# A change to a kernel

A Trainium2 kernel in raw Bass. Each change is traced through the code before it is run; then its result is given, and at the end why.

## The inputs

From the reference program:

~~~python
D_MODEL = 1024
BATCH = 1
SEQ = 256
DEPTH = 1
DEC_BATCH = 1
DEC_SEQ = 2048
PAST_LEN = 512
GRID_W = 64
H_RET = 4
HD_RET = 128
W_RET = H_RET * HD_RET
H_ML = 4
HD_ML = 128
W_ML = H_ML * HD_ML
MIX_W = W_RET + W_ML
N_DIR = 2
IN_COLS = 4 * W_RET + 4 * W_ML + 2 * N_DIR * H_ML
D_FF = 4 * D_MODEL
CHUNK = 128
CONV_W = 3
EPS = 1e-6
ROPE_BASE = 10000.0
F32 = jnp.float32
kernel_name = 'bidir_retention_mlstm_hybrid_dit_step'
_drawn_inputs = setup_inputs
def setup_inputs(seed: int = 0) -> dict:
    key = jax.random.key(seed)
    ks = jax.random.split(key, 26)
    def nrm(k, shape, s):
        return jax.random.normal(k, shape, F32) * s
    hidx = jnp.arange(H_RET, dtype=F32)
    gam = 1.0 - 2.0 ** (-5.0 - hidx)
    base_logit = jnp.log(gam) - jnp.log1p(-gam)
    f_bias = jnp.linspace(3.0, 6.0, H_ML, dtype=F32)
    i_b = nrm(ks[16], (DEPTH, N_DIR, 1, H_ML), 0.1)
    f_b = f_bias + nrm(ks[17], (DEPTH, N_DIR, 1, H_ML), 0.1)
    return {
        'x_prompt': nrm(ks[0], (BATCH, SEQ, D_MODEL), 1.0),
        'x_sample': nrm(ks[1], (DEC_BATCH, DEC_SEQ, D_MODEL), 1.0),
        'state_ret': nrm(ks[2], (DEC_BATCH, DEPTH, N_DIR, H_RET, HD_RET, HD_RET), 0.5),
        'state_mlstm_C': nrm(ks[3], (DEC_BATCH, DEPTH, N_DIR, H_ML, HD_ML, HD_ML), 0.5),
        'state_mlstm_n': nrm(ks[4], (DEC_BATCH, DEPTH, N_DIR, H_ML, HD_ML), 0.5),
        'state_mlstm_m': nrm(ks[5], (DEC_BATCH, DEPTH, N_DIR, H_ML), 0.5),
        'c': nrm(ks[6], (DEC_BATCH, D_MODEL), 1.0),
        'c_ctx': nrm(ks[7], (D_MODEL,), 1.0),
        'w_ada': nrm(ks[8], (DEPTH, D_MODEL, 6 * D_MODEL), 0.5 * D_MODEL ** -0.5),
        'b_ada': nrm(ks[9], (DEPTH, 6 * D_MODEL), 0.1),
        'norm1_g': 1.0 + nrm(ks[10], (DEPTH, D_MODEL), 0.05),
        'norm2_g': 1.0 + nrm(ks[11], (DEPTH, D_MODEL), 0.05),
        'w_in': nrm(ks[12], (DEPTH, D_MODEL, IN_COLS), D_MODEL ** -0.5),
        'conv_w': nrm(ks[13], (DEPTH, CONV_W, 2 * W_ML), CONV_W ** -0.5),
        'ret_decay_logit': base_logit + nrm(ks[14], (DEPTH, N_DIR, H_RET), 0.1),
        'mlstm_gate_bias': jnp.concatenate([i_b, f_b], axis=2),
        'ret_gn_g': 1.0 + nrm(ks[18], (DEPTH, W_RET), 0.05),
        'mlstm_gn_g': 1.0 + nrm(ks[19], (DEPTH, W_ML), 0.05),
        'w_out': nrm(ks[20], (DEPTH, MIX_W, D_MODEL), MIX_W ** -0.5),
        'w_ff1': nrm(ks[21], (DEPTH, D_MODEL, D_FF), D_MODEL ** -0.5),
        'w_ff2': nrm(ks[22], (DEPTH, D_FF, D_MODEL), D_FF ** -0.5),
        'final_g': 1.0 + nrm(ks[23], (D_MODEL,), 0.05),
    }
def setup_inputs(seed=0):
    import zlib
    import numpy as np
    out = dict(_drawn_inputs(seed))
    spreads = {}
    factors = {'state_ret': 4.597,
     'state_mlstm_C': 4.732,
     'state_mlstm_n': 8.0,
     'state_mlstm_m': 8.0,
     'ret_gn_g': 8.0,
     'mlstm_gn_g': 8.0,
     'norm2_g': 4.447}
    for name, (base, spread) in spreads.items():
        noise = np.random.default_rng([zlib.crc32(name.encode()), seed]).standard_normal(out[name].shape)
        drawn = base * np.exp(spread * noise) if base else spread * noise
        out[name] = __import__('jax').numpy.asarray(drawn.astype(out[name].dtype))
    for name, factor in factors.items():
        out[name] = (out[name] * factor).astype(out[name].dtype)
    return out
~~~

## The kernel

This version passes the check below. Parts that the changes do not touch are left out, as marked.

~~~python
from contextlib import ExitStack
import concourse.bass as bass
from concourse import mybir
# ... lines 4 to 9 stand in the diff
KT = D // P
HEADS = 4
HD = 128
W = HEADS * HD
AUG = HD + 1
CTX = 256
LAT = 2048
CTX_TILES = CTX // P
TILES = (CTX + LAT) // P
PAIRS = TILES // 2
TOKENS = CTX + LAT
FF = 4 * D
FF_CHUNKS = FF // P
BLK = 512
MOD = 6 * D
EPS = 1e-6
# ... lines 26 to 28 left out
ROWS = 8
FAR = 1e30
def over_tiles(engine, body):
    for j in range(2):
        body(0, j, 0)
    with engine.Fori(1, PAIRS) as pair:
        for j in range(2):
            body(pair, j, 1)
def build(nc, a, out):
    with ExitStack() as ctx:
        def dram(name, shape):
            return nc.dram_tensor(name, shape, F32).ap()
        s = {
            "mod": dram("mod_rows", [2, MOD]),
            "qkv": dram("qkv_rows", [TOKENS, 4 * W]),
            "mqk": dram("mqk_rows", [TOKENS + 4, 2 * W]),
            "mqk2": dram("conv_rows", [TOKENS, 2 * W]),
            "gate": dram("gate_rows_out", [TOKENS, D]),
            "rows": dram("scalar_rows", [5 * ROWS, TOKENS]),
            "mdec": dram("backward_decays", [TILES, HEADS]),
# ... lines 49 to 55 stand in the diff
            def sb(name, shape):
                return c2.enter_context(nc.sbuf_tensor(name, shape, F32))
            keep = {
                "ident": ident,
                "grows": sb("grows", [P, TOKENS]),
                "mret": sb("mret", [P, HEADS, P]),
                "qdec": sb("qdec", [P, 2, HEADS, P]),
# ... lines 63 to 67 left out
            gate_rows(nc, a, s, keep, out)
            backward_scan(nc, a, s, keep, out)
            forward_scan(nc, a, s, keep, out)
        keep = {"ident": ident}
        output(nc, a, s, keep)
        mlp(nc, a, s, keep, out)
class Scope:
# ... lines 75 to 82 stand in the diff
        self.sems.append(self.nc.alloc_semaphore(name=f"{self.name}_{name}"))
        return self.sems[-1]
# ... lines 85 to 90 stand in the diff
    with ExitStack() as ctx:
        m = Scope(nc, ctx, "mod")
        cond = m.sb("cond", [P, 2, KT])
        sig = m.sb("sig", [P, 2, KT])
        act_c = m.sb("act", [P, 2, KT])
        w = m.sb("w", [P, RING, KT, BLK])
        bias = m.sb("bias", [2, RING, BLK])
        row = m.sb("row", [2, 2, BLK])
        acc = m.ps("acc", [P, 2, BLK])
        cond_loaded, sig_done, silu_done = m.sem("cond_loaded"), m.sem("sig_done"), m.sem("silu_done")
        w_loaded = [m.sem(f"w_loaded{j}") for j in range(RING)]
        product, row_ready = m.sem("product"), m.sem("row_ready")
        row_stored = [m.sem(f"row_stored{j}") for j in range(2)]
        ident_loaded = m.sem("ident_loaded")
        w_ada = a["w_ada"][0].rearrange("(p k) n -> p k n", k=KT)
        block = ctx.enter_context(nc.Block())
# ... lines 107 to 113 left out
        def _(sp):
            sp.dma_start(cond[:, 0, :], a["c_ctx"].rearrange("(p k) -> p k", k=KT)).then_inc(cond_loaded, 16)
            sp.dma_start(cond[:, 1, :], a["c"][0].rearrange("(p k) -> p k", k=KT)).then_inc(cond_loaded, 16)
            sp.dma_start(keep["ident"][:, :], a["ident"]).then_inc(ident_loaded, 16)
            def load(r, j):
                n = r * RING + j
                if not (isinstance(r, int) and r == 0):
                    sp.wait_ge(row_ready, n - RING + 1)
                sp.dma_start(w[:, j, :, :], w_ada[:, :, bass.ts(n, BLK)]).then_inc(w_loaded[j], 16)
                sp.dma_start(bias[:, j, :], a["b_ada"][0:1, bass.ts(n, BLK)].to_broadcast([2, BLK])
                             ).then_inc(w_loaded[j], 16)
            over_blocks(sp, load)
            sp.wait_ge(ident_loaded, 16)
        @block.scalar
        def _(act):
            act.wait_ge(cond_loaded, 32)
            act.activation(sig[:, :, :], cond[:, :, :], ACT.Sigmoid).then_inc(sig_done, 1)
        @block.tensor
        def _(pe):
            pe.wait_ge(silu_done, 1)
            def multiply(r, j):
                n = r * RING + j
                pe.wait_ge(w_loaded[j], 32 * (r + 1))
                if not (isinstance(r, int) and n < 2):
                    pe.wait_ge(row_ready, n - 1)
                for k in range(KT):
                    last = pe.matmul(acc[0:2, j % 2, :], act_c[:, :, k], w[:, j, k, :], start=(k == 0), stop=(k == KT - 1))
                last.then_inc(product, 1)
            over_blocks(pe, multiply)
        @block.vector
        def _(dve):
            dve.wait_ge(sig_done, 1)
            dve.tensor_tensor(act_c[:, :, :], cond[:, :, :], sig[:, :, :], ALU.mult).then_inc(silu_done, 1)
            def add_bias(r, j):
                n = r * RING + j
                dve.wait_ge(product, n + 1)
                if not (isinstance(r, int) and n < 2):
                    dve.wait_ge(row_stored[j % 2], 16 * (2 * r + j // 2))
                dve.tensor_tensor(row[:, j % 2, :], acc[0:2, j % 2, :], bias[:, j, :], ALU.add).then_inc(row_ready, 1)
            over_blocks(dve, add_bias)
        @block.gpsimd
        def _(pool):
            def store(r, j):
                n = r * RING + j
                pool.wait_ge(row_ready, n + 1)
                pool.dma_start(s["mod"][:, bass.ts(n, BLK)], row[:, j % 2, :]).then_inc(row_stored[j % 2], 16)
            over_blocks(pool, store)
            for j in range(2):
                pool.wait_ge(row_stored[j], 16 * NB // 2)
# ... lines 163 to 167 left out
def projection(nc, a, s, keep):
    NB = 8
    ident = keep["ident"]
    with ExitStack() as ctx:
# ... lines 172 to 177 left out
        hT = m.sb("hT", [P, 2, KT, P])
# ... lines 179 to 183 left out
        scale = m.sb("scale", [P, D])
        rope = m.sb("rope", [P, 2, 2, HD // 2])
        turn = m.sb("turn", [P, 2, HEADS, HD // 2])
        junk = m.sb("junk", [P, D])
        ssq = m.sb("ssq", [P, 2])
        mean = m.sb("mean", [P, 2])
        rstd = m.sb("rstd", [P, 2])
        power = m.sb("power", [P, 1])
        zrow = m.sb("zrow", [4, 2 * W])
        acc = m.ps("acc", [P, 4, BLK])
        tps = m.ps("tps", [P, KT, P])
        gps = m.ps("gps", [P, BLK])
        w_loaded = [m.sem(f"w_loaded{n}") for n in range(NB)]
        wg_loaded, gb_loaded = m.sem("wg_loaded"), m.sem("gb_loaded")
        gb_zero, wg_zero, wg_ready = m.sem("gb_zero"), m.sem("wg_zero"), m.sem("wg_ready")
        mod_loaded, gnorm_loaded = m.sem("mod_loaded"), m.sem("gnorm_loaded")
        scale_ready = m.sem("scale_ready")
        x_loaded = [m.sem(f"x_loaded{j}") for j in range(2)]
        ssq_ready, mean_ready, rstd_ready = m.sem("ssq_ready"), m.sem("mean_ready"), m.sem("rstd_ready")
        scaled, h_ready = m.sem("scaled"), m.sem("h_ready")
        transposed, hT_ready = m.sem("transposed"), m.sem("hT_ready")
        product, gate_product = m.sem("product"), m.sem("gate_product")
# ... lines 206 to 212 left out
        power_ready = m.sem("power_ready")
        block = ctx.enter_context(nc.Block())
# ... lines 215 to 218 left out
            def load(pair, j, seq):
                t = 2 * pair + j
                if seq == 1:
                    sp.wait_ge(transposed, t - 1)
                src = a["x_sample"][0, bass.ts(t - CTX_TILES, P), :] if seq else a["x_prompt"][0, bass.ts(t, P), :]
                sp.dma_start(x[:, j, :], src).then_inc(x_loaded[j], 16)
                if seq:
                    sp.wait_ge(staged[1], t - 1)
                    sp.dma_start(rope[:, j, :, :], a["rope"][bass.ts(t - CTX_TILES, P), :, :]).then_inc(x_loaded[j], 16)
# ... lines 228 to 423 left out
def gate_rows(nc, a, s, keep, out):
    G = 64
# ... lines 426 to 435 left out
        final = m.sb("final", [G, 4, TILES, P])
# ... lines 437 to 449 left out
        block = ctx.enter_context(nc.Block())
# ... lines 451 to 459 left out
        def _(sp):
            sp.dma_start(logit[:, :], a["ret_decay_logit"].rearrange("o d h -> o (d h)").to_broadcast([P, 8])
                         ).then_inc(loaded, 16)
            sp.dma_start(shapes[:, :, :], a["shapes"]).then_inc(loaded, 16)
            sp.dma_start(cols[:, :], a["cols"]).then_inc(loaded, 16)
            sp.wait_ge(m_zero, 1)
            for d in range(2):
                sp.dma_start(m_in[32 * d:32 * d + 4, CTX_TILES:CTX_TILES + 1],
                             a["state_mlstm_m"][0, 0, d, :].rearrange("(h o) -> h o", o=1)).then_inc(m_loaded, 16)
# ... lines 469 to 562 left out
        def _(pool):
            pool.memset(m_in[:, :], 0.0).then_inc(m_zero, 1)
            pool.wait_ge(dve_step, DV_FINAL + 3 + 5)
            for kind, src in ((U, ping), (EN, pong), (WE, cum_b), (MX, logi), (WI, logf)):
                for d in range(2):
                    at = kind * ROWS + 4 * d
                    pool.dma_start(s["rows"][at:at + 4, :], src[32 * d:32 * d + 4, :, :].rearrange("p c t -> p (c t)")
                                   ).then_inc(stored, 16)
            for d in range(2):
                pool.dma_start(out["m"][0, 0, d, :].rearrange("(h o) -> h o", o=1), m_ctx[32 * d:32 * d + 4, :]
                               ).then_inc(stored, 16)
            pool.dma_start(s["mdec"].rearrange("c (h o) -> h c o", o=1), logf[32:36, :, 0:1], allow_slow_non_contiguous=True
                           ).then_inc(stored, 16)
            pool.wait_ge(stored, 13 * 16)
# ... lines 577 to 594 left out
        at = slice(W + h * AUG, W + (h + 1) * AUG)
        last = dve.scalar_tensor_tensor(out=new[:, at], in0=old[:, at], scalar=mdec(h),
                                        in1=kv_ml(h), op0=ALU.mult, op1=ALU.add)
# ... lines 598 to 626 left out
        block = ctx.enter_context(nc.Block())
# ... lines 628 to 660 left out
        def _(act):
            def silu(pair, j, seq):
                r = 2 * pair + j
                act.wait_ge(conv_sum, r + 1)
                if seq:
                    act.wait_ge(q_ready, r - 1)
                act.activation(sig[:, j, :], xs[:, j, 1, :], ACT.Sigmoid).then_inc(sig_ready, 1)
            over_tiles(act, silu)
# ... lines 669 to 754 left out
def forward_scan(nc, a, s, keep, out):
    ident = keep["ident"]
    with ExitStack() as ctx:
# ... lines 758 to 780 left out
        mean = m.sb("mean", [P, 8])
        var = m.sb("var", [P, 8])
        rstd = m.sb("rstd", [P, 8])
        power = m.sb("power", [P, 8])
# ... lines 785 to 802 left out
        squared, normed, y_ready = m.sem("squared"), m.sem("normed"), m.sem("y_ready")
        y_stored = [m.sem(f"y_stored{j}") for j in range(2)]
        zeroed, cached, ctx_stored = m.sem("zeroed"), m.sem("cached"), m.sem("ctx_stored")
        power_ready = m.sem("power_ready")
        block = ctx.enter_context(nc.Block())
# ... lines 808 to 867 left out
        def _(pe):
            def chunk_step(pair, j, seq):
# ... lines 870 to 896 left out
                for d in range(2):
                    for h in range(HEADS):
                        at = slice(W + h * AUG, W + (h + 1) * AUG)
                        pe.matmul(num(d, h), aml[:, d, h, :], v1[:, j, h, :], start=True, stop=False)
                        last = pe.matmul(num(d, h), mlq(d, h), (state if d == 0 else bst)[:, j, at],
# ... lines 902 to 905 left out
                for h in range(HEADS):
                    at = slice(h * HD, (h + 1) * HD)
                    pe.matmul(sc[:, 0, at], kret[:, at], qkv[:, j, 2, at], start=True, stop=True)
                for h in range(HEADS):
                    last = pe.matmul(kvm(h), kml[:, h * HD:(h + 1) * HD], v1[:, j, h, :], start=True, stop=True)
# ... lines 911 to 913 left out
        def _(dve):
# ... lines 915 to 917 left out
            def chunk_step(pair, j, seq):
# ... lines 919 to 924 left out
                for d in range(2):
                    for h in range(HEADS):
                        last = dve.scalar_tensor_tensor(out=wts[:, d, h, :], in0=wide[:, j, 0, 4 * d + h, :],
# ... lines 928 to 941 left out
                for d in range(2):
                    last = dve.tensor_tensor(aml[:, d, :, :], sc[:, 1, :].rearrange("p (h t) -> p h t", h=HEADS),
# ... lines 944 to 957 left out
                for d, dst in ((0, o[:, HEADS:2 * HEADS, :]), (1, hb[:, :, :])):
                    last = dve.tensor_tensor(dst.rearrange("p (b g) e -> p b g e", g=2), head_sum(d),
                                             den2[:, 4 * d:4 * d + 4].rearrange("p (b g o) -> p b g o", g=2, o=1)
                                             .to_broadcast([P, 2, 2, HD]), ALU.mult)
                last.then_inc(h_part, 1)
                dve.wait_ge(h_part, c + 1)
                dve.tensor_tensor(o[:, HEADS:2 * HEADS, :], o[:, HEADS:2 * HEADS, :], hb[:, :, :], ALU.add).then_inc(o_ready, 1)
# ... lines 965 to 972 left out
                dve.tensor_reduce(mean[:, :], o[:, :, :], AX_X, ALU.add).then_inc(norm_step, 1)
                dve.wait_ge(norm_step, 5 * c + 1)
                dve.tensor_scalar(mean[:, :], mean[:, :], 1.0 / HD, None, ALU.mult).then_inc(norm_step, 1)
                dve.wait_ge(norm_step, 5 * c + 2)
                wide_mean = mean[:, :].rearrange("p (h o) -> p h o", o=1).to_broadcast([P, 2 * HEADS, HD])
                dve.tensor_tensor(o[:, :, :], o[:, :, :], wide_mean, ALU.subtract).then_inc(centred, 1)
                dve.wait_ge(squared, c + 1)
                dve.wait_ge(centred, c + 1)
                dve.tensor_reduce(var[:, :], y[:, j, :].rearrange("p (h e) -> p h e", e=HD), AX_X, ALU.add).then_inc(norm_step, 1)
                dve.wait_ge(norm_step, 5 * c + 3)
                dve.tensor_scalar(var[:, :], var[:, :], 1.0 / HD, EPS, ALU.mult, ALU.add).then_inc(norm_step, 1)
                dve.wait_ge(norm_step, 5 * c + 5)
                wide_std = rstd[:, :].rearrange("p (h o) -> p h o", o=1).to_broadcast([P, 2 * HEADS, HD])
                dve.tensor_tensor(y[:, j, :].rearrange("p (h e) -> p h e", e=HD), o[:, :, :], wide_std, ALU.mult).then_inc(normed, 1)
                dve.wait_ge(normed, c + 1)
                dve.tensor_tensor(y[:, j, :], y[:, j, :], gate[:, j, :], ALU.mult).then_inc(y_ready, 1)
            over_tiles(dve, chunk_step)
        @block.gpsimd
        def _(pool):
            for j in range(2):
                last = pool.memset(v1[:, j, :, HD:AUG], 1.0)
            last.then_inc(ones_ready, 1)
            pool.memset(power[:, :], -0.5).then_inc(power_ready, 1)
            pool.wait_ge(power_ready, 1)
            def chunk_step(pair, j, seq):
# ... lines 998 to 1000 left out
                pool.tensor_tensor(kret[:, :].rearrange("p (h e) -> p h e", h=HEADS),
                                   qkv[:, j, 1, :].rearrange("p (h e) -> p h e", h=HEADS),
                                   keep["kdec"][:, 0:4].rearrange("p (h o) -> p h o", o=1).to_broadcast([P, HEADS, HD]),
                                   ALU.mult).then_inc(kret_ready, 1)
                pool.wait_ge(cols_ready, c + 1)
                pool.tensor_tensor(kml[:, :].rearrange("p (h e) -> p h e", h=HEADS),
                                   qk[:, j, W:2 * W].rearrange("p (h e) -> p h e", h=HEADS),
                                   cols[:, WE, 0:4].rearrange("p (h o) -> p h o", o=1).to_broadcast([P, HEADS, HD]),
                                   ALU.mult).then_inc(kml_ready, 1)
                pool.wait_ge(norm_step, 5 * c + 4)
                pool.tensor_tensor(rstd[:, :], var[:, :], power[:, :], ALU.pow).then_inc(norm_step, 1)
                pool.wait_ge(y_ready, c + 1)
                pool.dma_start(s["y"][bass.ts(c, P), :], y[:, j, :]).then_inc(y_stored[j], 16)
            over_tiles(pool, chunk_step)
            for j in range(2):
                pool.wait_ge(y_stored[j], 16 * PAIRS)
def output(nc, a, s, keep):
# ... lines 1018 to 1030 stand in the diff
        gain = m.sb("gain", [P, D])
        junk = m.sb("junk", [P, D])
        ssq = m.sb("ssq", [P, 2])
        rstd = m.sb("rstd", [P, 2])
        mean = m.sb("mean", [P, 2])
        power = m.sb("power", [P, 1])
# ... lines 1037 to 1045 stand in the diff
        x1_stored = [m.sem(f"x1_stored{j}") for j in range(2)]
        hT_stored = [m.sem(f"hT_stored{j}") for j in range(2)]
        power_ready = m.sem("power_ready")
        block = ctx.enter_context(nc.Block())
        @block.sync
        def _(sp):
            def load(pair, j, seq):
                t = 2 * pair + j
                if seq:
                    sp.wait_ge(x1_ready, t - 1)
                sp.dma_start(y[:, j, :], s["y"][bass.ts(t, P), :]).then_inc(loaded[j], 16)
                src = a["x_sample"][0, bass.ts(t - CTX_TILES, P), :] if seq else a["x_prompt"][0, bass.ts(t, P), :]
                sp.dma_start(x[:, j, :], src).then_inc(loaded[j], 16)
            for j in range(2):
# ... lines 1060 to 1066 stand in the diff
                                 ).then_inc(mod_loaded, 16)
            sp.dma_start(gain[:, :], a["norm2_g"].to_broadcast([P, D])).then_inc(mod_loaded, 16)
            with sp.Fori(1, PAIRS) as pair:
                for j in range(2):
                    load(pair, j, 1)
        @block.scalar
        def _(act):
            def tile_step(pair, j, seq):
# ... lines 1075 to 1117 stand in the diff
                                         op0=ALU.add, op1=ALU.mult).then_inc(scale_ready, 1)
# ... lines 1119 to 1125 stand in the diff
                dve.tensor_tensor(x1[:, j, :], acc[:, j, :, :].rearrange("p n c -> p (n c)"), g1[:, seq, :], ALU.mult
                                  ).then_inc(gated, 1)
                dve.wait_ge(gated, t + 1)
                dve.wait_ge(loaded[j], 32 * (pair + 1))
                dve.tensor_tensor(x1[:, j, :], x1[:, j, :], x[:, j, :], ALU.add).then_inc(x1_ready, 1)
                dve.wait_ge(ssq_ready, t + 1)
                dve.tensor_scalar(mean[:, j:j + 1], ssq[:, j:j + 1], 1.0 / D, EPS, ALU.mult, ALU.add).then_inc(rstd_step, 1)
                dve.wait_ge(rstd_step, 2 * t + 2)
                if seq:
                    dve.wait_ge(h_T, t - 1)
                dve.scalar_tensor_tensor(out=h[:, j, :], in0=x1[:, j, :], scalar=rstd[:, j:j + 1], in1=scale[:, seq, :],
# ... lines 1137 to 1142 stand in the diff
            pool.memset(power[:, :], -0.5).then_inc(power_ready, 1)
            pool.wait_ge(power_ready, 1)
            def store(pair, j, seq):
                t = 2 * pair + j
                pool.wait_ge(x1_ready, t + 1)
# ... lines 1148 to 1325 stand in the diff
        "b_ada", "norm1_g", "norm2_g", "w_in", "conv_w", "ret_decay_logit", "mlstm_gate_bias", "ret_gn_g", "mlstm_gn_g",
        "w_out", "w_ff1", "w_ff2", "final_g"]
_OUTS = [("y_p", (1, 256, 1024)), ("y_s", (1, 2048, 1024)), ("ret", (1, 1, 2, 4, 128, 128)), ("C", (1, 1, 2, 4, 128, 128)),
         ("n", (1, 1, 2, 4, 128)), ("m", (1, 1, 2, 4))]
def shape_constants():
    import numpy as np
    i = np.arange(128, dtype=np.float32)
# ... lines 1333 to 1337 left out
    rows = np.arange(2048, dtype=np.float32) // 64
    grid_cols = np.arange(2048, dtype=np.float32) % 64
# ... lines 1340 to 1359 left out
~~~

## The check

Each version is built for the chip and then run in the instruction-level simulator with its race detector on. The run must end, and the outputs must be finite and agree with the reference within bounds. A version can fail by a data race, a semaphore race, a deadlock, NaN or inf, wrong values, a read of memory that it has not written, or a refusal by the build. The simulator fills memory that was never written with NaN and refuses most reads of bytes that still belong to an earlier tile.

## Change 1, to the kernel above

~~~diff
--- before.py
+++ after.py
@@ -4,6 +4,7 @@
 ALU = mybir.AluOpType
 ACT = mybir.ActivationFunctionType
 F32 = mybir.dt.float32
+F32R = mybir.dt.float32r
 AX_X = mybir.AxisListType.X
 P = 128
 D = 1024
@@ -49,7 +50,7 @@
             "bst": dram("backward_states", [TILES, P, STATE]),
             "y": dram("mixed_rows", [TOKENS, D]),
             "x1": dram("residual_rows", [TOKENS, D]),
-            "h2T": dram("mlp_in", [P, KT, TOKENS]),
+            "h2T": dram("mlp_in", [P, 2, KT, TOKENS]),
         }
         ident = ctx.enter_context(nc.sbuf_tensor("ident", [P, P], F32))
         with ExitStack() as c2:
@@ -75,8 +76,8 @@
     def __init__(self, nc, ctx, name):
         self.nc, self.ctx, self.name, self.sems = nc, ctx, name, []
         ctx.callback(self.close)
-    def sb(self, name, shape):
-        return self.ctx.enter_context(self.nc.sbuf_tensor(f"{self.name}_{name}", shape, F32))
+    def sb(self, name, shape, dtype=F32):
+        return self.ctx.enter_context(self.nc.sbuf_tensor(f"{self.name}_{name}", shape, dtype))
     def ps(self, name, shape):
         return self.ctx.enter_context(self.nc.psum_tensor(f"{self.name}_{name}", shape, F32))
     def sem(self, name):
@@ -85,6 +86,12 @@
     def close(self):
         self.nc.clear_and_free_semaphores(self.sems)
         self.nc.all_engine_barrier()
+def product(pe, acc, n, left, right):
+    for k in range(n):
+        pe.matmul(acc, left(1, k), right(0, k), start=(k == 0), stop=False)
+        pe.matmul(acc, left(0, k), right(1, k), start=False, stop=False)
+        last = pe.matmul(acc, left(0, k), right(0, k), start=False, stop=(k == n - 1))
+    return last
 def modulation(nc, a, s, keep):
     NB = MOD // BLK
     RING = 4
@@ -1018,13 +1025,14 @@
     ident = keep["ident"]
     with ExitStack() as ctx:
         m = Scope(nc, ctx, "out")
-        w = m.sb("w", [P, KT, D])
+        w = m.sb("w", [P, 2, KT, D], F32R)
+        raw = m.sb("raw", [P, KT, BLK])
         y = m.sb("y", [P, 2, D])
         x = m.sb("x", [P, 2, D])
-        yT = m.sb("yT", [P, 2, KT, P])
+        yT = m.sb("yT", [P, 2, 2, KT, P], F32R)
         x1 = m.sb("x1", [P, 2, D])
         h = m.sb("h", [P, 2, D])
-        hT = m.sb("hT", [P, 2, KT, P])
+        hT = m.sb("hT", [P, 2, 2, KT, P], F32R)
         g1 = m.sb("g1", [P, 2, D])
         shift = m.sb("shift", [P, 2, D])
         scale = m.sb("scale", [P, 2, D])
@@ -1037,9 +1045,10 @@
         yT_ps = m.ps("yT_ps", [P, KT, P])
         hT_ps = m.ps("hT_ps", [P, KT, P])
         acc = m.ps("acc", [P, 2, 2, BLK])
+        w_hi, w_lo, yT_lo, hT_lo = m.sem("w_hi"), m.sem("w_lo"), m.sem("yT_lo"), m.sem("hT_lo")
         w_loaded, mod_loaded, scale_ready = m.sem("w_loaded"), m.sem("mod_loaded"), m.sem("scale_ready")
         loaded = [m.sem(f"loaded{j}") for j in range(2)]
-        y_T, yT_ready, product = m.sem("y_T"), m.sem("yT_ready"), m.sem("product")
+        y_T, yT_ready, product_done = m.sem("y_T"), m.sem("yT_ready"), m.sem("product_done")
         gated, x1_ready, ssq_ready = m.sem("gated"), m.sem("x1_ready"), m.sem("ssq_ready")
         rstd_step, scaled, h_ready = m.sem("rstd_step"), m.sem("scaled"), m.sem("h_ready")
         h_T, hT_ready = m.sem("h_T"), m.sem("hT_ready")
@@ -1060,7 +1069,8 @@
                 load(0, j, 0)
             w_out = a["w_out"][0].rearrange("(k p) n -> p k n", p=P)
             for n in range(2):
-                sp.dma_start(w[:, :, n * BLK:(n + 1) * BLK], w_out[:, :, n * BLK:(n + 1) * BLK]).then_inc(w_loaded, 16)
+                sp.wait_ge(w_lo, n)
+                sp.dma_start(raw[:, :, :], w_out[:, :, n * BLK:(n + 1) * BLK]).then_inc(w_loaded, 16)
             for seq in range(2):
                 for dst, at in ((g1, 2), (shift, 3), (scale, 4)):
                     sp.dma_start(dst[:, seq, :], s["mod"][seq:seq + 1, at * D:(at + 1) * D].to_broadcast([P, D])
@@ -1075,43 +1085,49 @@
                 t = 2 * pair + j
                 act.wait_ge(y_T, t + 1)
                 if seq:
-                    act.wait_ge(product, t - 1)
-                act.activation(yT[:, j, :, :], yT_ps[:, :, :], ACT.Copy).then_inc(yT_ready, 1)
+                    act.wait_ge(product_done, t - 1)
+                act.activation(yT[:, j, 0, :, :], yT_ps[:, :, :], ACT.Copy).then_inc(yT_ready, 1)
                 act.wait_ge(x1_ready, t + 1)
                 act.wait_ge(ssq_ready, t)
                 if seq:
                     act.wait_ge(rstd_step, 2 * (t - 1))
                 act.activation(junk[:, :], x1[:, j, :], ACT.Square, accum_out=ssq[:, j:j + 1]).then_inc(ssq_ready, 1)
                 act.wait_ge(h_T, t + 1)
-                act.wait_ge(hT_stored[j], 16 * pair)
-                act.activation(hT[:, j, :, :], hT_ps[:, :, :], ACT.Copy).then_inc(hT_ready, 1)
+                act.wait_ge(hT_stored[j], 32 * pair)
+                act.activation(hT[:, j, 0, :, :], hT_ps[:, :, :], ACT.Copy).then_inc(hT_ready, 1)
+            for n in range(2):
+                act.wait_ge(w_loaded, 16 * (n + 1))
+                act.activation(w[:, 0, :, n * BLK:(n + 1) * BLK], raw[:, :, :], ACT.Copy).then_inc(w_hi, 1)
             over_tiles(act, tile_step)
         @block.tensor
         def _(pe):
-            pe.wait_ge(w_loaded, 32)
+            pe.wait_ge(w_lo, 2)
             def tile_step(pair, j, seq):
                 t = 2 * pair + j
                 pe.wait_ge(loaded[j], 32 * (pair + 1))
-                pe.wait_ge(yT_ready, t)
+                pe.wait_ge(yT_lo, t)
                 for k in range(KT):
                     last = pe.transpose(yT_ps[:, k, :], y[:, j, k * P:(k + 1) * P], ident[:, :])
                 last.then_inc(y_T, 1)
-                pe.wait_ge(yT_ready, t + 1)
+                pe.wait_ge(yT_lo, t + 1)
                 if seq:
                     pe.wait_ge(gated, t - 1)
                 for n in range(2):
-                    for k in range(KT):
-                        last = pe.matmul(acc[:, j, n, :], yT[:, j, k, :], w[:, k, n * BLK:(n + 1) * BLK],
-                                         start=(k == 0), stop=(k == KT - 1))
-                last.then_inc(product, 1)
+                    last = product(pe, acc[:, j, n, :], KT, lambda part, k: yT[:, j, part, k, :],
+                                   lambda part, k: w[:, part, k, n * BLK:(n + 1) * BLK])
+                last.then_inc(product_done, 1)
                 pe.wait_ge(h_ready, t + 1)
-                pe.wait_ge(hT_ready, t)
+                pe.wait_ge(hT_lo, t)
                 for k in range(KT):
                     last = pe.transpose(hT_ps[:, k, :], h[:, j, k * P:(k + 1) * P], ident[:, :])
                 last.then_inc(h_T, 1)
             over_tiles(pe, tile_step)
         @block.vector
         def _(dve):
+            for n in range(2):
+                dve.wait_ge(w_hi, n + 1)
+                at = slice(n * BLK, (n + 1) * BLK)
+                dve.tensor_tensor(w[:, 1, :, at], raw[:, :, :], w[:, 0, :, at].bitcast(F32), ALU.subtract).then_inc(w_lo, 1)
             dve.wait_ge(mod_loaded, 7 * 16)
             for seq in range(2):
                 dve.scalar_tensor_tensor(out=scale[:, seq, :], in0=scale[:, seq, :], scalar=1.0, in1=gain[:, :],
@@ -1119,7 +1135,10 @@
             dve.wait_ge(scale_ready, 2)
             def tile_step(pair, j, seq):
                 t = 2 * pair + j
-                dve.wait_ge(product, t + 1)
+                dve.wait_ge(yT_ready, t + 1)
+                dve.tensor_tensor(yT[:, j, 1, :, :], yT_ps[:, :, :], yT[:, j, 0, :, :].bitcast(F32), ALU.subtract
+                                  ).then_inc(yT_lo, 1)
+                dve.wait_ge(product_done, t + 1)
                 dve.wait_ge(x1_stored[j], 16 * pair)
                 if seq:
                     dve.wait_ge(h_ready, t - 1)
@@ -1137,6 +1156,9 @@
                                          op0=ALU.mult, op1=ALU.mult).then_inc(scaled, 1)
                 dve.wait_ge(scaled, t + 1)
                 dve.tensor_tensor(h[:, j, :], h[:, j, :], shift[:, seq, :], ALU.add).then_inc(h_ready, 1)
+                dve.wait_ge(hT_ready, t + 1)
+                dve.tensor_tensor(hT[:, j, 1, :, :], hT_ps[:, :, :], hT[:, j, 0, :, :].bitcast(F32), ALU.subtract
+                                  ).then_inc(hT_lo, 1)
             over_tiles(dve, tile_step)
         @block.gpsimd
         def _(pool):
@@ -1148,178 +1170,228 @@
                 pool.dma_start(s["x1"][bass.ts(t, P), :], x1[:, j, :]).then_inc(x1_stored[j], 16)
                 pool.wait_ge(rstd_step, 2 * t + 1)
                 pool.tensor_tensor(rstd[:, j:j + 1], mean[:, j:j + 1], power[:, 0:1], ALU.pow).then_inc(rstd_step, 1)
-                pool.wait_ge(hT_ready, t + 1)
-                pool.dma_start(s["h2T"][:, :, bass.ts(t, P)], hT[:, j, :, :]).then_inc(hT_stored[j], 16)
+                pool.wait_ge(hT_lo, t + 1)
+                for part in range(2):
+                    pool.dma_start(s["h2T"][:, part, :, bass.ts(t, P)], hT[:, j, part, :, :].bitcast(F32)).then_inc(hT_stored[j], 16)
             over_tiles(pool, store)
             for j in range(2):
                 pool.wait_ge(x1_stored[j], 16 * PAIRS)
-                pool.wait_ge(hT_stored[j], 16 * PAIRS)
+                pool.wait_ge(hT_stored[j], 32 * PAIRS)
 def mlp(nc, a, s, keep, out):
-    BLOCKS = [(at, min(BLK, TOKENS - at)) for at in range(0, TOKENS, BLK)]
-    NBL = len(BLOCKS)
+    HALF = TILES // 2
+    HT = HALF * P
+    BLOCKS = 3
+    SIZE = HT // BLOCKS
+    PB = SIZE // P
+    CHUNK_PAIRS = FF_CHUNKS // 2
     with ExitStack() as ctx:
         m = Scope(nc, ctx, "mlp")
-        hT = m.sb("hT", [P, KT, TOKENS])
-        total = m.sb("total", [P, TILES, D])
-        w1 = m.sb("w1", [P, 2, KT, P])
-        w2 = m.sb("w2", [P, 2, D])
-        fT = m.sb("fT", [P, 2, TOKENS])
-        up = m.ps("up", [P, 2, BLK])
+        hT = m.sb("hT", [P, 2, KT, HT], F32R)
+        total = m.sb("total", [P, HALF, D])
+        raw1 = m.sb("raw1", [P, 2, KT, P])
+        raw2 = m.sb("raw2", [P, 2, D])
+        w1 = m.sb("w1", [P, 2, 2, KT, P], F32R)
+        w2 = m.sb("w2", [P, 2, 2, D], F32R)
+        rel = m.sb("rel", [P, 2, SIZE])
+        sq = m.sb("sq", [P, 2, SIZE])
+        fT = m.sb("fT", [P, 2, 2, HT], F32R)
+        x1 = m.sb("x1", [P, 2, D])
+        g2 = m.sb("g2", [P, 2, D])
+        gain = m.sb("gain", [P, D])
+        ssq = m.sb("ssq", [P, 2])
+        mean = m.sb("mean", [P, 2])
+        rstd = m.sb("rstd", [P, 2])
+        power = m.sb("power", [P, 1])
+        up = m.ps("up", [P, BLOCKS, BLK])
         down = m.ps("down", [P, 4, BLK])
-        hT_loaded = [m.sem(f"hT_loaded{i}") for i in range(NBL)]
+        hT_loaded = [m.sem(f"hT_loaded{i}") for i in range(BLOCKS)]
         w_loaded = [m.sem(f"w_loaded{j}") for j in range(2)]
-        total_zero = m.sem("total_zero")
-        up_done, relu_done, squared = m.sem("up_done"), m.sem("relu_done"), m.sem("squared")
+        w_hi, w_lo = m.sem("w_hi"), m.sem("w_lo")
+        up_done, relu_done, sq_ready, f_hi, f_lo = (m.sem(n) for n in ("up_done", "relu_done", "sq_ready", "f_hi", "f_lo"))
         down_done, added = m.sem("down_done"), m.sem("added")
+        g2_loaded, gain_loaded, power_ready = m.sem("g2_loaded"), m.sem("gain_loaded"), m.sem("power_ready")
+        gated, x2_ready, ssq_ready = m.sem("gated"), m.sem("x2_ready"), m.sem("ssq_ready")
+        mean_ready, rstd_ready, y_ready = m.sem("mean_ready"), m.sem("rstd_ready"), m.sem("y_ready")
+        x1_loaded = [m.sem(f"x1_loaded{j}") for j in range(2)]
+        y_stored = [m.sem(f"y_stored{j}") for j in range(2)]
         w_ff1 = a["w_ff1"][0].rearrange("(k p) f -> p k f", p=P)
         w_ff2 = a["w_ff2"][0]
-        matmuls = ctx.enter_context(ExitStack())
-        block = matmuls.enter_context(nc.Block())
-        def bank(j, i):
-            return (NBL * j + i) % 2
-        def over_chunks(engine, body):
+        block = ctx.enter_context(nc.Block())
+        def down_bank(j, t, n):
+            return (2 * HALF * j + 2 * t + n) % 4
+        def over_chunks(engine, half, body):
+            lead = half * CHUNK_PAIRS
             for j in range(2):
-                body(0, j)
-            with engine.Fori(1, FF_CHUNKS // 2) as pair:
+                body(lead, j, half)
+            with engine.Fori(lead + 1, lead + CHUNK_PAIRS) as pair:
                 for j in range(2):
-                    body(pair, j)
+                    body(pair, j, half)
         @block.sync
         def _(sp):
-            def load(pair, j):
+            def load_w(pair, j, half):
                 f = 2 * pair + j
-                if not isinstance(pair, int):
-                    sp.wait_ge(down_done, 2 * TILES * (f - 1))
-                sp.dma_start(w1[:, j, :, :], w_ff1[:, :, bass.ts(f, P)]).then_inc(w_loaded[j], 16)
-                sp.dma_start(w2[:, j, :], w_ff2[bass.ts(f, P), :]).then_inc(w_loaded[j], 16)
-            load(0, 0)
-            for i, (at, size) in enumerate(BLOCKS):
-                sp.dma_start(hT[:, :, at:at + size], s["h2T"][:, :, at:at + size]).then_inc(hT_loaded[i], 16)
-            load(0, 1)
-            with sp.Fori(1, FF_CHUNKS // 2) as pair:
-                for j in range(2):
-                    load(pair, j)
+                at = f - half * FF_CHUNKS
+                if not (isinstance(pair, int) and pair == 0):
+                    sp.wait_ge(w_lo, 2 * (f - 1))
+                sp.dma_start(raw1[:, j, :, :], w_ff1[:, :, bass.ts(at, P)]).then_inc(w_loaded[j], 16)
+                sp.dma_start(raw2[:, j, :], w_ff2[bass.ts(at, P), :]).then_inc(w_loaded[j], 16)
+            def load_x1(t):
+                if t >= 2:
+                    sp.wait_ge(y_stored[t % 2], 16 * (t // 2))
+                sp.dma_start(x1[:, t % 2, :], s["x1"][t * P:(t + 1) * P, :]).then_inc(x1_loaded[t % 2], 16)
+            sp.dma_start(gain[:, :], a["final_g"].rearrange("(o n) -> o n", o=1).to_broadcast([P, D])).then_inc(gain_loaded, 16)
+            for seq in range(2):
+                sp.dma_start(g2[:, seq, :], s["mod"][seq:seq + 1, 5 * D:6 * D].to_broadcast([P, D])).then_inc(g2_loaded, 16)
+            for half in range(2):
+                lead = half * CHUNK_PAIRS
+                if half:
+                    sp.wait_ge(up_done, BLOCKS * FF_CHUNKS)
+                for i in range(BLOCKS):
+                    for part in range(2):
+                        sp.dma_start(hT[:, part, :, i * SIZE:(i + 1) * SIZE].bitcast(F32),
+                                     s["h2T"][:, part, :, half * HT + i * SIZE:half * HT + (i + 1) * SIZE]
+                                     ).then_inc(hT_loaded[i], 16)
+                    if i == 0:
+                        load_w(lead, 0, half)
+                load_w(lead, 1, half)
+                for i in range(2):
+                    load_x1(half * HALF + i)
+                with sp.Fori(lead + 1, lead + CHUNK_PAIRS) as pair:
+                    for j in range(2):
+                        load_w(pair, j, half)
+                for t in range(half * HALF, (half + 1) * HALF):
+                    if t + 2 < (half + 1) * HALF:
+                        load_x1(t + 2)
         @block.scalar
         def _(act):
-            def activate(pair, j):
+            def activate(pair, j, half):
                 f = 2 * pair + j
-                for i, (at, size) in enumerate(BLOCKS):
-                    q = NBL * f + i
+                act.wait_ge(w_loaded[j], 32 * (pair + 1))
+                if not (isinstance(pair, int) and f < 2):
+                    act.wait_ge(up_done, BLOCKS * (f - 1))
+                act.activation(w1[:, j, 0, :, :], raw1[:, j, :, :], ACT.Copy).then_inc(w_hi, 1)
+                if not (isinstance(pair, int) and f < 2):
+                    act.wait_ge(down_done, 2 * HALF * (f - 1))
+                act.activation(w2[:, j, 0, :], raw2[:, j, :], ACT.Copy).then_inc(w_hi, 1)
+                for i in range(BLOCKS):
+                    q = BLOCKS * f + i
+                    b = (BLOCKS * j + i) % 2
+                    ahead = not (isinstance(pair, int) and q < 2)
                     act.wait_ge(up_done, q + 1)
-                    if not isinstance(pair, int) and i == 0:
-                        act.wait_ge(down_done, 2 * TILES * (f - 1))
-                    act.activation(fT[:, j, at:at + size], up[:, bank(j, i), 0:size], ACT.Relu
-                                   ).then_inc(relu_done, 1)
+                    if ahead:
+                        act.wait_ge(f_hi, q - 1)
+                    act.activation(rel[:, b, :], up[:, i, 0:SIZE], ACT.Relu).then_inc(relu_done, 1)
+                    if ahead:
+                        act.wait_ge(f_lo, q - 1)
                     act.wait_ge(relu_done, q + 1)
-                    act.activation(fT[:, j, at:at + size], fT[:, j, at:at + size], ACT.Square).then_inc(squared, 1)
-            over_chunks(act, activate)
+                    act.activation(sq[:, b, :], rel[:, b, :], ACT.Square).then_inc(sq_ready, 1)
+                    if i == 0 and not (isinstance(pair, int) and f < 2):
+                        act.wait_ge(down_done, 2 * HALF * (f - 1))
+                    act.activation(fT[:, j, 0, i * SIZE:(i + 1) * SIZE], rel[:, b, :], ACT.Square).then_inc(f_hi, 1)
+            for half in range(2):
+                over_chunks(act, half, activate)
+                for t in range(half * HALF, (half + 1) * HALF):
+                    act.wait_ge(x2_ready, t + 1)
+                    if t:
+                        act.wait_ge(ssq_ready, t)
+                    if t >= 2:
+                        act.wait_ge(mean_ready, t - 1)
+                    act.activation(total[:, t % HALF, :], x1[:, t % 2, :], ACT.Square, accum_out=ssq[:, t % 2:t % 2 + 1]
+                                   ).then_inc(ssq_ready, 1)
         @block.tensor
         def _(pe):
-            def multiply(pair, j):
+            def multiply(pair, j, half):
                 f = 2 * pair + j
-                pe.wait_ge(w_loaded[j], 32 * (pair + 1))
-                for i, (at, size) in enumerate(BLOCKS):
-                    q = NBL * f + i
+                pe.wait_ge(w_lo, 2 * f + 1)
+                for i in range(BLOCKS):
                     if isinstance(pair, int) and j == 0:
-                        pe.wait_ge(hT_loaded[i], 16)
-                    if not (isinstance(pair, int) and q < 2):
-                        pe.wait_ge(relu_done, q - 1)
-                    for k in range(KT):
-                        last = pe.matmul(up[:, bank(j, i), 0:size], w1[:, j, k, :], hT[:, k, at:at + size],
-                                         start=(k == 0), stop=(k == KT - 1))
+                        pe.wait_ge(hT_loaded[i], 32 * (half + 1))
+                    if not (isinstance(pair, int) and f == 0):
+                        pe.wait_ge(relu_done, BLOCKS * (f - 1) + i + 1)
+                    last = product(pe, up[:, i, 0:SIZE], KT, lambda part, k: w1[:, j, part, k, :],
+                                   lambda part, k: hT[:, part, k, i * SIZE:(i + 1) * SIZE])
                     last.then_inc(up_done, 1)
-                for t in range(TILES):
-                    if t * P % BLK == 0:
-                        pe.wait_ge(squared, NBL * f + t * P // BLK + 1)
+                pe.wait_ge(w_lo, 2 * f + 2)
+                for t in range(HALF):
+                    if t % PB == 0:
+                        pe.wait_ge(f_lo, BLOCKS * f + t // PB + 1)
                     for n in range(2):
-                        q = 2 * TILES * f + 2 * t + n
+                        q = 2 * HALF * f + 2 * t + n
                         if not (isinstance(pair, int) and q < 4):
                             pe.wait_ge(added, q - 3)
-                        pe.matmul(down[:, (2 * t + n) % 4, :], fT[:, j, t * P:(t + 1) * P], w2[:, j, n * BLK:(n + 1) * BLK],
-                                  start=True, stop=True).then_inc(down_done, 1)
-            over_chunks(pe, multiply)
+                        last = product(pe, down[:, down_bank(j, t, n), :], 1, lambda part, k: fT[:, j, part, t * P:(t + 1) * P],
+                                       lambda part, k: w2[:, j, part, n * BLK:(n + 1) * BLK])
+                        last.then_inc(down_done, 1)
+            for half in range(2):
+                over_chunks(pe, half, multiply)
         @block.vector
         def _(dve):
-            dve.wait_ge(total_zero, 1)
-            def add(pair, j):
+            def add(pair, j, half):
                 f = 2 * pair + j
-                for t in range(TILES):
+                first = isinstance(pair, int) and pair == half * CHUNK_PAIRS and j == 0
+                for i in range(BLOCKS):
+                    q = BLOCKS * f + i
+                    b = (BLOCKS * j + i) % 2
+                    dve.wait_ge(f_hi, q + 1)
+                    at = slice(i * SIZE, (i + 1) * SIZE)
+                    dve.tensor_tensor(fT[:, j, 1, at], sq[:, b, :], fT[:, j, 0, at].bitcast(F32), ALU.subtract).then_inc(f_lo, 1)
+                for t in range(HALF):
                     for n in range(2):
-                        q = 2 * TILES * f + 2 * t + n
+                        q = 2 * HALF * f + 2 * t + n
                         dst = total[:, t, n * BLK:(n + 1) * BLK]
                         dve.wait_ge(down_done, q + 1)
-                        if not (isinstance(pair, int) and f == 0):
-                            dve.wait_ge(added, q - 2 * TILES + 1)
-                        dve.tensor_tensor(dst, dst, down[:, (2 * t + n) % 4, :], ALU.add).then_inc(added, 1)
-            over_chunks(dve, add)
+                        if first:
+                            dve.tensor_copy(dst, down[:, down_bank(j, t, n), :]).then_inc(added, 1)
+                        else:
+                            dve.wait_ge(added, q - 2 * HALF + 1)
+                            dve.tensor_tensor(dst, dst, down[:, down_bank(j, t, n), :], ALU.add).then_inc(added, 1)
+            def finish(t):
+                j = t % 2
+                f = total[:, t % HALF, :]
+                dve.tensor_tensor(f, f, g2[:, int(t >= CTX_TILES), :], ALU.mult).then_inc(gated, 1)
+                dve.wait_ge(gated, t + 1)
+                dve.wait_ge(x1_loaded[j], 16 * (t // 2 + 1))
+                dve.tensor_tensor(x1[:, j, :], x1[:, j, :], f, ALU.add).then_inc(x2_ready, 1)
+            def scale(t):
+                j = t % 2
+                dve.wait_ge(ssq_ready, t + 1)
+                dve.tensor_scalar(mean[:, j:j + 1], ssq[:, j:j + 1], 1.0 / D, EPS, ALU.mult, ALU.add).then_inc(mean_ready, 1)
+                dve.wait_ge(rstd_ready, t + 1)
+                dve.wait_ge(x2_ready, t + 1)
+                dve.scalar_tensor_tensor(out=x1[:, j, :], in0=x1[:, j, :], scalar=rstd[:, j:j + 1], in1=gain[:, :],
+                                         op0=ALU.mult, op1=ALU.mult).then_inc(y_ready, 1)
+            dve.wait_ge(gain_loaded, 16)
+            dve.wait_ge(g2_loaded, 32)
+            for half in range(2):
+                over_chunks(dve, half, add)
+                dve.wait_ge(added, 2 * HALF * FF_CHUNKS * (half + 1))
+                first, end = half * HALF, (half + 1) * HALF
+                finish(first)
+                for t in range(first, end):
+                    if t + 1 < end:
+                        finish(t + 1)
+                    scale(t)
         @block.gpsimd
         def _(pool):
-            pool.memset(total[:, :, :], 0.0).then_inc(total_zero, 1)
-        matmuls.close()
-        final = ctx.enter_context(nc.Block())
-        flat = hT[:, :, :].rearrange("p k t -> p (k t)")
-        x1 = flat[:, 0:2 * D].rearrange("p (j n) -> p j n", j=2)
-        g2 = flat[:, 2 * D:4 * D].rearrange("p (j n) -> p j n", j=2)
-        gain = flat[:, 4 * D:5 * D]
-        junk = flat[:, 5 * D:6 * D]
-        ssq = flat[:, 6 * D:6 * D + 2]
-        rstd = flat[:, 6 * D + 2:6 * D + 4]
-        mean = flat[:, 6 * D + 4:6 * D + 6]
-        power = flat[:, 6 * D + 6:6 * D + 7]
-        power_ready = m.sem("power_ready")
-        mod_loaded, gated, x2_ready, ssq_ready = m.sem("mod_loaded"), m.sem("gated"), m.sem("x2_ready"), m.sem("ssq_ready")
-        rstd_step, y_ready = m.sem("rstd_step"), m.sem("y_ready")
-        x1_loaded = [m.sem(f"x1_loaded{j}") for j in range(2)]
-        y_stored = [m.sem(f"y_stored{j}") for j in range(2)]
-        @final.sync
-        def _(sp):
-            for seq in range(2):
-                sp.dma_start(g2[:, seq, :], s["mod"][seq:seq + 1, 5 * D:6 * D].to_broadcast([P, D])).then_inc(mod_loaded, 16)
-            sp.dma_start(gain, a["final_g"].rearrange("(o n) -> o n", o=1).to_broadcast([P, D])).then_inc(mod_loaded, 16)
-            def load(pair, j, seq):
-                t = 2 * pair + j
-                if seq:
-                    sp.wait_ge(y_stored[j], 16 * pair)
-                sp.dma_start(x1[:, j, :], s["x1"][bass.ts(t, P), :]).then_inc(x1_loaded[j], 16)
-            over_tiles(sp, load)
-        @final.scalar
-        def _(act):
-            def square(pair, j, seq):
-                t = 2 * pair + j
-                act.wait_ge(x2_ready, t + 1)
-                act.wait_ge(ssq_ready, t)
-                if seq:
-                    act.wait_ge(rstd_step, 2 * (t - 1))
-                act.activation(junk, x1[:, j, :], ACT.Square, accum_out=ssq[:, j:j + 1]).then_inc(ssq_ready, 1)
-            over_tiles(act, square)
-        @final.vector
-        def _(dve):
-            dve.wait_ge(mod_loaded, 48)
-            def tile_step(pair, j, seq):
-                t = 2 * pair + j
-                f = total[:, bass.ds(t, 1), :].rearrange("p o n -> p (o n)")
-                dve.tensor_tensor(f, f, g2[:, seq, :], ALU.mult).then_inc(gated, 1)
-                dve.wait_ge(gated, t + 1)
-                dve.wait_ge(x1_loaded[j], 16 * (pair + 1))
-                dve.tensor_tensor(x1[:, j, :], x1[:, j, :], f, ALU.add).then_inc(x2_ready, 1)
-                dve.wait_ge(ssq_ready, t + 1)
-                dve.tensor_scalar(mean[:, j:j + 1], ssq[:, j:j + 1], 1.0 / D, EPS, ALU.mult, ALU.add).then_inc(rstd_step, 1)
-                dve.wait_ge(rstd_step, 2 * t + 2)
-                dve.wait_ge(x2_ready, t + 1)
-                dve.scalar_tensor_tensor(out=x1[:, j, :], in0=x1[:, j, :], scalar=rstd[:, j:j + 1], in1=gain,
-                                         op0=ALU.mult, op1=ALU.mult).then_inc(y_ready, 1)
-            over_tiles(dve, tile_step)
-        @final.gpsimd
-        def _(pool):
+            def split_w(pair, j, half):
+                f = 2 * pair + j
+                for i, (raw, parts) in enumerate(((raw1[:, j, :, :].rearrange("p k n -> p (k n)"),
+                                                   w1[:, j, :, :, :].rearrange("p c k n -> p c (k n)")),
+                                                  (raw2[:, j, :], w2[:, j, :, :]))):
+                    pool.wait_ge(w_hi, 2 * f + i + 1)
+                    pool.tensor_tensor(parts[:, 1, :], raw, parts[:, 0, :].bitcast(F32), ALU.subtract).then_inc(w_lo, 1)
             pool.memset(power[:, :], -0.5).then_inc(power_ready, 1)
             pool.wait_ge(power_ready, 1)
-            def store(pair, j, seq):
-                t = 2 * pair + j
-                pool.wait_ge(rstd_step, 2 * t + 1)
-                pool.tensor_tensor(rstd[:, j:j + 1], mean[:, j:j + 1], power[:, 0:1], ALU.pow).then_inc(rstd_step, 1)
-                pool.wait_ge(y_ready, t + 1)
-                dst = out["y_s"][0, bass.ts(t - CTX_TILES, P), :] if seq else out["y_p"][0, bass.ts(t, P), :]
-                pool.dma_start(dst, x1[:, j, :]).then_inc(y_stored[j], 16)
-            over_tiles(pool, store)
+            for half in range(2):
+                over_chunks(pool, half, split_w)
+                for t in range(half * HALF, (half + 1) * HALF):
+                    j = t % 2
+                    pool.wait_ge(mean_ready, t + 1)
+                    pool.tensor_tensor(rstd[:, j:j + 1], mean[:, j:j + 1], power[:, 0:1], ALU.pow).then_inc(rstd_ready, 1)
+                    pool.wait_ge(y_ready, t + 1)
+                    dst = out["y_p"][0, t * P:(t + 1) * P, :] if t < CTX_TILES else \
+                        out["y_s"][0, (t - CTX_TILES) * P:(t - CTX_TILES + 1) * P, :]
+                    pool.dma_start(dst, x1[:, j, :]).then_inc(y_stored[j], 16)
             for j in range(2):
                 pool.wait_ge(y_stored[j], 16 * PAIRS)
 _INS = ["x_prompt", "x_sample", "state_ret", "state_mlstm_C", "state_mlstm_n", "state_mlstm_m", "c", "c_ctx", "w_ada",
~~~

### Trace

1. The diff, hunk by hunk.
- `F32R` is added, `h2T` becomes `[P, 2, KT, TOKENS]`, and `Scope.sb` takes a dtype.
- Module function `product` issues three matmuls per k: lo·hi, hi·lo, hi·hi.
- `output`: `w`, `yT` and `hT` gain a part axis in F32R. `raw` and semaphores `w_hi, w_lo, yT_lo, hT_lo` are new, and semaphore `product` becomes `product_done`.
- `output` engines: SP loads `raw` twice; ACT writes the high parts; DVE writes the low parts; PE waits on the `_lo` semaphores; Pool stores two parts, so `hT_stored` counts 32.
- `mlp` is rewritten: two halves of 9 tiles, 3 blocks of 384, `up` 3 banks, `down` 4 banks, a split of weights by ACT and Pool, a split of f by ACT and DVE, and the final norm inside the same block.

2. Names. Does a local `product` hide the function? `modulation` and `projection` assign their own local semaphore. `output` now assigns only `product_done`, and `mlp` assigns none, so the calls in both reach the function. The lambdas read j, n, t, i and are called at once, before the loop variable moves.

3. SBUF in `mlp`, bytes per partition: hT 2·8·1152·4 = 73728; total 36864 (110592); raw1 and raw2 16384 (126976); w1 and w2 32768 (159744); rel and sq 6144 (165888); fT 18432 (184320); x1 8192, g2 8192, gain 4096 (204800); small ones and ident about 540 → 205340. The Trainium skill's SBUF page gives about 208 KiB usable, 212992. Over 7 KiB remain. `output` sums to 65536 + 16384 + six buffers of 8192 for y, x, x1, h and the like, two of 16384, gain and junk: about 180 KB. PSUM: 2+2+4 = 8 banks in `output`, 3+4 = 7 in `mlp`.

4. Accumulation. `start=(k == 0)` sits on the first of the three matmuls only, and `stop` on the third of the last k. For `down`, n=1, so k=0 is first and last. Each group owns one bank: 384 fp32 is 1536 bytes in a 2 KiB bank. No second group opens in it before the first ends.

5. `output`, weights. SP: `wait_ge(w_lo, 0)`, load raw, then `wait_ge(w_lo, 1)`. ACT waits `w_loaded` 16, copies, w_hi=1. DVE waits w_hi 1, subtracts, w_lo=1. SP then overwrites raw, whose two readers are behind w_lo. The mod rows load afterwards; DVE reaches `mod_loaded` only after w_lo=2, so no cycle. PE begins at w_lo 2.

6. `output`, tiles. t=0: PE transposes, ACT writes part 0, DVE part 1 (yT_lo=1), PE multiplies, DVE forms x1 and h, PE transposes h, ACT writes hT part 0, DVE hT_lo=1. t=1: PE waits `yT_lo, 1` before yT_ps and `hT_lo, 1` before hT_ps; both readers of each PSUM tile are finished, since DVE itself followed ACT. t=2: ACT waits `product_done, 1`, so slot 0 is free, and DVE's low write is behind ACT's. For hT, `hT_stored[j], 32 * pair` at t=2 asks 32, both DMAs of tile 0. Those of tile 2 are issued only after that wait, so no later increments can fill it. t=17: 32·8 = 256 for slot 1, eight earlier tiles. End: 32·9 = 288.
Is there a cycle from DVE waiting at `hT_ready` before tile t+1? ACT needs h_T, PE needs h_ready, already incremented by DVE. Pool's pow needs rstd_step only. It moves.

7. `mlp` weights. f=0 and f=1 load without a wait. f=2 waits `w_lo` 2, chunk 0 split by Pool, which followed ACT. ACT at f=2 waits up_done 3 before w1 slot 0 and down_done 18 before w2 slot 0; both finish chunk 0. Pool's low write follows w_hi. At f=32 (pair 16, int) `f < 2` is false and the waits stay: up_done 93, down_done 558. SP asks w_lo 62 and then 64 for f=33: all 32 chunks split, reachable in half 0. Column index `f - 32` restarts at 0. w_loaded 32·(pair+1) reaches 1024 at pair 31.

8. f split. b = (3j+i)%2 equals q%2, because 6·pair is even. q=2 waits f_hi 1 and f_lo 1, releasing rel and sq of q=0. Does DVE have sq when it waits only on f_hi? Both are ACT instructions in order, sq before fT; the skill's tensor page calls ACT strict FIFO, and a queue alone does not prove landing. The f_hi increment is at completion of the later write on that same engine, the form that `last.then_inc` uses throughout. No printed line waits on sq_ready, so this remains a small doubt rather than a fault. fT slot j at f waits down_done 18(f-1), chunk f-2 finished.

9. PE. `relu_done, 3(f-1)+i+1` frees up bank i. Down bank (18j+2t+n)%4 equals q%4, as 36·pair is divisible by 4; `added, q-3` frees it. f_lo waits: PB=3, t=0,3,6 ask 3f+1, 3f+2, 3f+3. Possible cycle at ACT i=2 of chunk f: it needs f_lo 3f+1, DVE must finish adds of f-1, PE's downs of f-1 precede its ups of f. It closes without needing ACT again.

10. `total`. No memset now: is every slice written first? `first` holds for pair = lead, j=0, and `tensor_copy` covers t 0..8, n 0..1. Otherwise `added, q-17` covers write q-18. In half 1 the copy replaces what ACT's Square left in total; DVE waited `ssq_ready, t+1` in `scale(t)` for t=8.

11. Half boundary. hT reload waits up_done 96 = 3·32. PE asks hT_loaded 64 at f=32. SP's `load_x1(9)` waits y_stored[1] 64: tiles 1,3,5,7. `load_x1(10)` waits y_stored[0] 80: tiles 0,2,4,6,8. Half 0's epilogue needs nothing that SP issues later than its tail loop, which loads 2..8. Epilogue: finish(0), finish(1), scale(0), store 0, load x1(2), finish(2). x1_loaded for t=9 is 80, five loads. Final 16·9 = 144.

12. Epilogue scalars. ssq slot: ACT at t waits mean_ready t-1, whose read was t-2. mean slot: DVE has waited rstd_ready of t-2. rstd slot: Pool waited y_ready of t-2. Square overwrites total[t%9] after x2_ready t+1, DVE's read done.

13. Operand legality. DVE subtractions take one PSUM input at most; Pool touches only SBUF. Both stores and reloads of F32R bytes use `.bitcast(F32)`, so the DMA does not cast; the skill's DMA page says a float32r destination would cast, a Pool-only feature. Would the builder object that hT in `mlp` is filled by a plain F32 DMA and read by matmul as F32R? The bytes were rounded when ACT and DVE wrote them in `output`; about such a build check the Trainium skill does not say. Values: only lo·lo is dropped, a small term.

14. Weighing. No slot, bank or count fails. The riskiest new access is SP's reload of hT for half 1, closed by `sp.wait_ge(up_done, BLOCKS * FF_CHUNKS)`. What remains is a possible build objection to F32R operands. The forecast is a pass.

Verdict before the run: it passes the check (chance of passing: 80 in 100).

### Result

The version passed the check.

## Why change 1 passed

A near version deadlocked:

~~~text
DeadlockException: Deadlock detected!
simulate(): machine quiescent with 7 timeline(s) still parked — deadlock:
  Core 0: PL waits for DVE, DVE waits for SP, SP waits for PL.
  The program has branches, so an instruction said to be still to come may never run.
  Core 0: PL is stuck at I-6865 (TensorTensor, kernel.py:1394): mlp_mean_ready (Sem120) is 1 and must be >= 2. DVE I-6279 (TensorScalarPtr, kernel.py:1363) would add 1, but comes 3 instructions after I-6274, where DVE is stuck; 16 more instructions would add to it.
[cut]
~~~

From that version to this one:

~~~diff
--- before.py
+++ after.py
@@ -1197,5 +1197,5 @@
         fT = m.sb("fT", [P, 2, 2, HT], F32R)
         x1 = m.sb("x1", [P, 2, D])
-        g2 = m.sb("g2", [P, D])
+        g2 = m.sb("g2", [P, 2, D])
         gain = m.sb("gain", [P, D])
         ssq = m.sb("ssq", [P, 2])
@@ -1241,4 +1241,6 @@
                 sp.dma_start(x1[:, t % 2, :], s["x1"][t * P:(t + 1) * P, :]).then_inc(x1_loaded[t % 2], 16)
             sp.dma_start(gain[:, :], a["final_g"].rearrange("(o n) -> o n", o=1).to_broadcast([P, D])).then_inc(gain_loaded, 16)
+            for seq in range(2):
+                sp.dma_start(g2[:, seq, :], s["mod"][seq:seq + 1, 5 * D:6 * D].to_broadcast([P, D])).then_inc(g2_loaded, 16)
             for half in range(2):
                 lead = half * CHUNK_PAIRS
@@ -1259,9 +1261,4 @@
                         load_w(pair, j, half)
                 for t in range(half * HALF, (half + 1) * HALF):
-                    if t == CTX_TILES:
-                        sp.wait_ge(gated, CTX_TILES)
-                    if t in (0, CTX_TILES):
-                        seq = int(t == CTX_TILES)
-                        sp.dma_start(g2[:, :], s["mod"][seq:seq + 1, 5 * D:6 * D].to_broadcast([P, D])).then_inc(g2_loaded, 16)
                     if t + 2 < (half + 1) * HALF:
                         load_x1(t + 2)
@@ -1352,7 +1349,5 @@
                 j = t % 2
                 f = total[:, t % HALF, :]
-                if t in (0, CTX_TILES):
-                    dve.wait_ge(g2_loaded, 16 * (1 + int(t == CTX_TILES)))
-                dve.tensor_tensor(f, f, g2[:, :], ALU.mult).then_inc(gated, 1)
+                dve.tensor_tensor(f, f, g2[:, int(t >= CTX_TILES), :], ALU.mult).then_inc(gated, 1)
                 dve.wait_ge(gated, t + 1)
                 dve.wait_ge(x1_loaded[j], 16 * (t // 2 + 1))
@@ -1367,4 +1362,5 @@
                                          op0=ALU.mult, op1=ALU.mult).then_inc(y_ready, 1)
             dve.wait_ge(gain_loaded, 16)
+            dve.wait_ge(g2_loaded, 32)
             for half in range(2):
                 over_chunks(dve, half, add)
~~~

The easiest place to break is the half 0 epilogue, where DVE, Pool and SP feed each other through two x1 slots. DVE runs `finish(t + 1)` before `scale(t)`, so anything `finish(2)` needs must arrive without tile 1 being stored.

In this version both g2 rows are loaded before the half loop, into `g2[:, seq, :]`, and `dve.wait_ge(g2_loaded, 32)` stands before the chunks. `finish(2)` then needs only x1 of tile 2. SP loads that after `y_stored[0]` reaches 16, the store of tile 0, which follows `scale(0)`, issued earlier on DVE.

The near version had one g2 row. Its second load came at t = 2 of SP's tail loop, behind t = 1's `load_x1(3)`, which waits for `y_stored[1]` to reach 16, the store of tile 1. DVE's `finish(2)` waited for `g2_loaded` 32 ahead of `scale(1)`. Pool could not store tile 1 without `mean_ready` 2, which `scale(1)` gives. The message prints that end: `mlp_mean_ready` is 1 and must be 2, with PL waiting for DVE, DVE for SP and SP for PL. The SP and DVE waits are cut from the message and come from the code. The rule is the code's own: each queue meets its waits in order, and these three form a cycle.

The trace in hindsight. The forecast was right. Step 11 decided it, with "finish(0), finish(1), scale(0), store 0, load x1(2), finish(2)". It never named the g2 loads or `g2_loaded`, the wait on which the near version fell, so the closure is incomplete.

Step 3 is false in "six buffers of 8192": y, x, x1, h, g1, shift and scale are seven, and the sum is 180224 bytes. Step 6 is false in "Pool's pow needs rstd_step only": `pool.wait_ge(x1_ready, t + 1)` stands before it, and the previous tile's `hT_lo` wait too; no cycle results.

The pass settles, for the checker, step 13's doubt about F32R operands and step 8's about the unwaited `sq_ready`; neither is settled for a chip. Step 13's "bytes were rounded" was a guess.

To carry over. When an epilogue finishes tile t + 1 before scaling tile t, check that every load `finish` waits for is issued on its queue ahead of any wait for the store of tile t; a reload of a shared row counts as much as the ring buffer.
